# A change to a kernel

A Trainium2 kernel in Tile for eight cores. Each change is traced through the code before it is run; then its result is given, and at the end why.

## The inputs

From the reference program:

~~~python
D_MODEL = 1024
BATCH = 1
SEQ = 512
DEPTH = 2
CHUNK = 64
N_A_LAYERS = DEPTH // 2
N_B_LAYERS = DEPTH - N_A_LAYERS
EPS = 1e-6
SGU_BLOCK = 128
SGU_WIDTH = 2 * D_MODEL
SGU_GROUPS = 8
SGU_GROUP_DIM = SGU_WIDTH // SGU_GROUPS
N_HEADS = 16
HEAD_DIM = D_MODEL // N_HEADS
Q_BLOCK = 128
N_GROUPS = 4
EXPERTS_PER_GROUP = 8
N_EXPERTS = N_GROUPS * EXPERTS_PER_GROUP
TOP_K = 2
D_EXPERT = D_MODEL // 2
EXPERT_BLOCK = 128
kernel_name = "yoco_gmlp_fox_hmoe_trunk"
_drawn_inputs = setup_float32
def setup_float32(seed: int = 0) -> dict:
    key = jax.random.key(0)
    ks = jax.random.split(key, 32)
    def nrm(k, shape, scale):
        return jax.random.normal(k, shape, jnp.float32) * scale
    def gain(k, shape):
        return 1.0 + 0.02 * jax.random.normal(k, shape, jnp.float32)
    NA, NB, L = N_A_LAYERS, N_B_LAYERS, DEPTH
    return {
        "x": nrm(ks[0], (BATCH, SEQ, D_MODEL), 1.0),
        "a_norm": gain(ks[1], (NA, D_MODEL)),
        "a_w_in": nrm(ks[2], (NA, D_MODEL, 2 * SGU_WIDTH), D_MODEL ** -0.5),
        "a_b_in": nrm(ks[3], (NA, 2 * SGU_WIDTH), 0.01),
        "a_v_norm": gain(ks[4], (NA, SGU_WIDTH)),
        "a_w_s": nrm(ks[5], (NA, SGU_GROUPS, SGU_BLOCK, SGU_BLOCK), SGU_BLOCK ** -0.5),
        "a_b_s": gain(ks[6], (NA, SGU_GROUPS, SGU_BLOCK)),
        "a_w_out": nrm(ks[7], (NA, SGU_WIDTH, D_MODEL), SGU_WIDTH ** -0.5),
        "kv_norm": gain(ks[8], (D_MODEL,)),
        "kv_w": nrm(ks[9], (D_MODEL, 2 * D_MODEL + N_HEADS), D_MODEL ** -0.5),
        "kv_b_f": nrm(ks[10], (N_HEADS,), 0.01),
        "k_norm": gain(ks[11], (HEAD_DIM,)),
        "b_norm": gain(ks[12], (NB, D_MODEL)),
        "b_w_qg": nrm(ks[13], (NB, D_MODEL, 2 * D_MODEL), D_MODEL ** -0.5),
        "q_norm": gain(ks[14], (NB, HEAD_DIM)),
        "b_w_out": nrm(ks[15], (NB, D_MODEL, D_MODEL), D_MODEL ** -0.5),
        "m_norm": gain(ks[16], (L, D_MODEL)),
        "m_w_group": nrm(ks[17], (L, D_MODEL, N_GROUPS), D_MODEL ** -0.5),
        "m_b_group": nrm(ks[18], (L, N_GROUPS), 0.01),
        "m_w_expert": nrm(ks[19], (L, D_MODEL, N_EXPERTS), D_MODEL ** -0.5),
        "m_b_expert": nrm(ks[20], (L, N_EXPERTS), 0.01),
        "m_w1": nrm(ks[21], (L, N_EXPERTS, D_MODEL, D_EXPERT), D_MODEL ** -0.5),
        "m_w3": nrm(ks[22], (L, N_EXPERTS, D_MODEL, D_EXPERT), D_MODEL ** -0.5),
        "m_w2": nrm(ks[23], (L, N_EXPERTS, D_EXPERT, D_MODEL), D_EXPERT ** -0.5),
    }
def setup_float32(seed=0):
    import zlib
    import numpy as np
    out = dict(_drawn_inputs(seed))
    spreads = {}
    factors = {'a_b_in': 2.969,
     'kv_norm': 3.213,
     'kv_b_f': 8.0,
     'k_norm': 8.0,
     'b_norm': 4.08,
     'q_norm': 5.244,
     'm_b_group': 3.181,
     'm_b_expert': 3.165}
    for name, (base, spread) in spreads.items():
        noise = np.random.default_rng([zlib.crc32(name.encode()), seed]).standard_normal(out[name].shape)
        drawn = base * np.exp(spread * noise) if base else spread * noise
        out[name] = __import__('jax').numpy.asarray(drawn.astype(out[name].dtype))
    for name, factor in factors.items():
        out[name] = (out[name] * factor).astype(out[name].dtype)
    return out
def setup_inputs():
    return {k: jnp.asarray(v).astype(jnp.bfloat16) for k, v in setup_float32(0).items()}
~~~

## The kernel

This version passes the check below. Parts that the changes do not touch are left out, as marked.

~~~python
import concourse.tile as tile
import concourse.bass as bass
from concourse import mybir
from concourse.masks import make_identity
F32 = mybir.dt.float32
BF = mybir.dt.bfloat16
F16 = mybir.dt.float16
I32 = mybir.dt.int32
U32 = mybir.dt.uint32
ALU = mybir.AluOpType
ACT = mybir.ActivationFunctionType
AX = mybir.AxisListType
RG = [list(range(8))]
C = 80
EPS = 1e-6
def input_shard_spec():
    s = ("core_a", "core_b", "hbm")
    return {
        "m_w1": (None, s, None, None),
        "m_w3": (None, s, None, None),
        "m_w2": (None, s, None, None),
        "a_w_s": (None, s, None, None),
        "a_b_s": (None, s, None),
        "a_v_norm": (None, s),
    }
def kernel(tc, ins, outs):
    nc = tc.nc
    V, S, G, T, SP = nc.vector, nc.scalar, nc.gpsimd, nc.tensor, nc.sync
# ... lines 29 to 31 left out
    es = ExitStack()
    with es:
        cst = es.enter_context(tc.sbuf_pool(name="cst", bufs=1))
# ... lines 35 to 37 left out
        per = es.enter_context(tc.sbuf_pool(name="per", bufs=1))
        def psum(name, dt=F32):
            return ps.tile([128, 2048 // (4 if dt == F32 else 2)], dt, name=name, tag="ps")
        def a2a(dst, src, pattern, kind="rearrange"):
            with tc.collective(replica_groups=RG, shared_outs=[dst], sems=1) as cc:
                (recv,) = cc.sems
                inc = cc.remote_dma_broadcast_einops(dst, src, remote_sem=recv, **{kind: pattern})
                cc.wait_inc(recv, inc, acquire=[dst])
        phA = tc.sbuf_pool(name="phA", bufs=1)
        pa = phA.__enter__()
        x_sb = pa.tile([128, 4, 1024], BF, name="x_sb")
        VR = cst.tile([8, 128], BF, name="VR")
        S.dma_start(out=VR[:], in_=ins["a_norm"][0].rearrange("(a p) -> a p", p=128))
# ... lines 51 to 53 left out
        VL = cst.tile([34, 128], BF, name="VL")
        def rows(eng, t, r0, src, n):
            eng.dma_start(out=t[r0:r0 + n, :], in_=src.rearrange("(a p) -> a p", p=128))
        BR = cst.tile([1, 640], BF, name="BR")
        BL = cst.tile([1, 80], BF, name="BL")
        V.memset(BL[:], -1e30)
        win = pa.tile([128, 8, 512], BF, name="win")
        wi = ins["a_w_in"][0].rearrange("(a p) f -> p a f", p=128)
        SP.dma_start(out=win[:, :, 256:512], in_=wi[:, :, bass.ds(pid * 256 + 2048, 256)])
        VU = cst.tile([2, 128], BF, name="VU")
        SP.dma_start(out=VU[:], in_=ins["a_b_in"][0, bass.ds(pid * 256, 256)].rearrange("(a p) -> a p", p=128))
        SP.dma_start(out=BR[:, 0:256], in_=ins["a_b_in"][0:1, bass.ds(pid * 256 + 2048, 256)])
        S.dma_start(out=BR[:, 256:384], in_=ins["a_b_s"][0, 0:1, :])
        S.dma_start(out=BR[:, 384:640], in_=ins["a_v_norm"][0:1, :])
        SP.dma_start(out=win[:, :, 0:256], in_=wi[:, :, bass.ds(pid * 256, 256)])
        ws_sb = pa.tile([128, 128], BF, name="ws_sb")
        S.dma_start(out=ws_sb[:], in_=ins["a_w_s"][0, 0])
        xo = per.tile([128, 512], BF, name="xo")
        for n in range(2):
            SP.dma_start(out=xo[n * 64:(n + 1) * 64, :], in_=ins["x"][0, bass.ds(pid * 64, 64), n * 512:(n + 1) * 512])
        awo = [pa.tile([128, 8, 1024], BF, name=f"awo{h}") for h in range(2)]
        def load_awo(h):
            SP.dma_start(out=awo[h][:], in_=ins["a_w_out"][0, h * 1024:(h + 1) * 1024, :].rearrange("(a p) f -> p a f", p=128))
        load_awo(0)
        wr_raw = cst.tile([128, 2, 8, 40], BF, name="wr_raw")
        V.memset(wr_raw[:], 0.0)
        fzb = cst.tile([4, 1], BF, name="fzb")
# ... lines 81 to 93 left out
        for h in range(2):
            SP.dma_start(out=fzb[2 * h:2 * h + 2, :], in_=ins["kv_b_f"][bass.ds(pid * 2, 2)].unsqueeze(1))
        def gate(dst, src):
            G.tensor_copy(dst, src)
        def alloc_expert(l, e, pool):
            return dict(w1=pool.tile([128, 8, 512], BF, name=f"w1_{l}_{e}", tag="w1"),
                        w3=pool.tile([128, 8, 512], BF, name=f"w3_{l}_{e}", tag="w3"),
                        w2=pool.tile([128, 4, 1024], BF, name=f"w2_{l}_{e}", tag="w2"), l=l, e=e)
        def load_w(W, which, src):
            w = W[which]
            gate(w[0:1, 0, 0:1], src)
            SP.dma_start(out=w[:], in_=ins["m_" + which][W["l"], W["e"]].rearrange("(a p) f -> p a f", p=128))
        wall = per.tile([128, 8, 516], F16, name="wall")
        kvv = ins["kv_w"][:, :].rearrange("(a p) f -> p a f", p=128)
        qgv = ins["b_w_qg"][0].rearrange("(a p) f -> p a f", p=128)
        def load_attn(wk_raw, wq_raw):
            SP.dma_start(out=wk_raw[:, :, 0:128], in_=kvv[:, :, bass.ds(pid * 128, 128)])
            SP.dma_start(out=wk_raw[:, :, 128:256], in_=kvv[:, :, bass.ds(pid * 128 + 1024, 128)])
            SP.dma_start(out=wk_raw[:, :, 256:258], in_=kvv[:, :, bass.ds(pid * 2 + 2048, 2)])
            SP.dma_start(out=wq_raw[:, :, 0:128], in_=qgv[:, :, bass.ds(pid * 128, 128)])
            SP.dma_start(out=wq_raw[:, :, 128:256], in_=qgv[:, :, bass.ds(pid * 128 + 1024, 128)])
        idf = cst.tile([128, 128], F32, name="idf")
        ones_f = cst.tile([128, 128], F32, name="ones_f")
        V.memset(ones_f[:], 1.0)
        G.affine_select(out=idf[:], in_=ones_f[:], pattern=[[-1, 128]], compare_op=ALU.is_equal, fill=0.0, base=0, channel_multiplier=1)
        idb = cst.tile([128, 128], BF, name="idb")
        idh = cst.tile([128, 128], F16, name="idh")
        V.tensor_copy(idb[:], idf[:])
        V.tensor_copy(idh[:], idf[:])
        dup = cst.tile([64, 128], BF, name="dup")
        for h in range(2):
            V.tensor_copy(dup[:, h * 64:(h + 1) * 64], idf[0:64, 0:64])
        ones_b = cst.tile([128, 128], BF, name="ones_b")
        V.memset(ones_b[:], 1.0)
        hsum = cst.tile([128, 128], F32, name="hsum")
# ... lines 129 to 131 left out
        Lt = cst.tile([64, 128], BF, name="Lt")
        G.affine_select(out=Lt[:], in_=ones_b[0:64, :], pattern=[[0, 2], [1, 64]], compare_op=ALU.is_gt, fill=0.0, base=0, channel_multiplier=-1)
        negm = cst.tile([128, 128], BF, name="negm")
        zer = cst.tile([128, 128], BF, name="zer")
        V.memset(zer[:], 0.0)
        G.affine_select(out=negm[:], in_=zer[:], pattern=[[-1, 128]], compare_op=ALU.is_ge, fill=-1e30, base=0, channel_multiplier=1)
        ioc = cst.tile([128, 128], F16, name="ioc")
        iot = cst.tile([128, 32], F32, name="iot")
        G.iota(ioc[:], pattern=[[1, 128]], base=1, channel_multiplier=0, allow_small_or_imprecise_dtypes=True)
        G.iota(iot[:], pattern=[[1, 32]], base=0, channel_multiplier=0, allow_small_or_imprecise_dtypes=True)
        one4 = cst.tile([4, 512], F32, name="one4")
        V.memset(one4[:], 1.0)
        rowm = cst.tile([4, 1], F32, name="rowm")
        G.iota(rowm[:], pattern=[[0, 1]], base=0, channel_multiplier=1, allow_small_or_imprecise_dtypes=True)
        self_ = cst.tile([4, 2, 128], F32, name="self_")
        G.iota(self_[:], pattern=[[-1, 2], [0, 128]], base=0, channel_multiplier=1, allow_small_or_imprecise_dtypes=True)
        selb = cst.tile([4, 2, 128], F32, name="selb")
        V.tensor_scalar(out=selb[:], in0=self_[:], scalar1=2.0, scalar2=None, op0=ALU.is_equal)
        sel4 = cst.tile([4, 2, 128], F16, name="sel4")
        V.scalar_tensor_tensor(out=sel4[:], in0=self_[:], scalar=0.0, in1=selb[:], op0=ALU.is_equal, op1=ALU.add)
        V.tensor_scalar(out=rowm[:], in0=rowm[:], scalar1=2.0, scalar2=-1.0, op0=ALU.is_ge, op1=ALU.mult)
        epsc = cst.tile([128, 1], F32, name="epsc")
        V.memset(epsc[:], EPS)
        bd64 = cst.tile([128, 128], BF, name="bd64")
# ... lines 156 to 158 left out
        mhalf = cst.tile([128, 16], F32, name="mhalf")
# ... lines 160 to 162 left out
        vec = cst.tile([128, 46], F32, name="vec")
        V.tensor_copy(vec[:, 0:8], pv[:, 0:8])
        bcv = pa.tile([128, 512], F32, name="bcv")
        bc = cst.tile([128, 80], F32, name="bc")
        jk = cst.tile([128, 512], BF, name="jk")
        V.memset(jk[:], 0.0)
        def warm_pe(n):
            pj = psum("pj")
            for _ in range(n):
                T.matmul(pj[:], lhsT=idb[:], rhs=jk[:], start=True, stop=True)
        def rsqrt(dst, src, n, scale):
            V.tensor_scalar(out=dst, in0=src, scalar1=scale, scalar2=EPS, op0=ALU.mult, op1=ALU.add)
            G.tensor_tensor(out=dst, in0=dst, in1=mhalf[:, 0:n], op=ALU.pow)
        sq = pa.tile([128, 1024], BF, name="sq")
        ss = pa.tile([128, 4], F32, name="ss")
        rx = pa.tile([128, 4], F32, name="rx")
        xhi = pa.tile([128, 8, 512], F16, name="xhi")
        xlo = pa.tile([128, 8, 512], F16, name="xlo")
        W0 = [alloc_expert(0, e, wts) for e in range(3)]
        pz = [psum(f"pz{t}") for t in range(4)]
        def vmm(d):
            for t in range(4):
                for xx in (xhi, xlo):
                    T.matmul(pz[t][:, 0:256], lhsT=xx[:, d, t * 128:(t + 1) * 128], rhs=win[:, d, 256:512],
                             start=d == 0 and xx is xhi, stop=d == 7 and xx is xlo)
        warm_pe(6)
        for d in range(8):
# ... lines 190 to 209 left out
        vf = pa.tile([128, 4, 256], F32, name="vf")
        vss = pa.tile([128, 4], F32, name="vss")
# ... lines 212 to 215 left out
        vsr = pa.tile([128, 8, 4], F32, name="vsr")
# ... lines 217 to 220 left out
        uT = pa.tile([128, 2, 512], F32, name="uT")
        pu = []
        for j in range(2):
# ... lines 224 to 228 left out
            if j == 0:
                prb = psum("prb")
                for t in range(4):
                    dg = pa.tile([128, 128], F32, name="dg", tag="dg", bufs=2)
                    V.tensor_scalar(out=dg[:], in0=idf[:], scalar1=rx[:, t:t + 1], scalar2=None, op0=ALU.mult)
                    T.matmul(prb[:, t * 128:(t + 1) * 128], lhsT=ones_f[:], rhs=dg[:], start=True, stop=True)
                rb = pa.tile([128, 512], F32, name="rb")
# ... lines 236 to 240 left out
                wsT = pa.tile([128, 128], BF, name="wsT")
                V.tensor_copy(wsT[:], pw[:, 0:128])
                V.memset(wsT[64:128, 0:64], 0.0)
                bs4 = pa.tile([1, 4, 128], BF, name="bs4")
# ... lines 245 to 247 left out
        vst = pa.tile([128, 4], F32, name="vst")
        V.tensor_reduce(out=vst[:], in_=vsr[:].rearrange("p r f -> p f r"), axis=AX.X, op=ALU.add)
        rv = pa.tile([128, 4], F32, name="rv")
        rsqrt(rv[:], vst[:], 4, 1.0 / 2048)
        vhi = pa.tile([128, 4, 256], F16, name="vhi")
        vlo = pa.tile([128, 4, 256], F16, name="vlo")
# ... lines 254 to 256 left out
        V.tensor_tensor(out=uT[:, 1, :], in0=pu[1][:], in1=rb[:], op=ALU.mult)
        S.activation(out=uT[:, 1, :], in_=uT[:, 1, :], func=ACT.Gelu_apprx_tanh, bias=vec[:, 9:10])
        grs = []
        for j in range(2):
# ... lines 261 to 265 left out
            gs = pa.tile([128, 8, 2, 64], F16, name=f"gs{j}")
            t1 = pa.tile([128, 8, 64], F32, name="t1", tag="t1", bufs=2)
# ... lines 268 to 270 left out
            gr = pa.tile([128, 8, 2, 64], F16, name=f"gr{j}")
# ... lines 272 to 274 left out
        g = grs[1][0][0:1, 0, 0, 0:1]
        load_w(W0[0], "w1", g)
        load_w(W0[0], "w3", g)
        load_w(W0[0], "w2", g)
        warm_pe(7)
        pv2 = psum("pv2", BF)
        T.transpose(pv2[:, 0:34], VL[:], idb[0:34, 0:34])
# ... lines 282 to 285 left out
        wr = cst.tile([128, 2, 8, 40], F32, name="wr")
        for l in range(2):
            V.tensor_tensor(out=wr[:, l], in0=wr_raw[:, l], in1=vec[:, 28 + 8 * l:36 + 8 * l].unsqueeze(2).to_broadcast([128, 8, 40]), op=ALU.mult)
        fzf = cst.tile([4, 1], F32, name="fzf")
        V.tensor_copy(fzf[:], fzb[:])
        qg8 = cst.tile([128, 1], F32, name="qg8")
        V.tensor_scalar(out=qg8[:], in0=vec[:, 45:46], scalar1=0.125, scalar2=None, op0=ALU.mult)
        x1 = per.tile([128, 512], F32, name="x1")
# ... lines 294 to 302 left out
        V.tensor_tensor(out=x1[:], in0=po[:], in1=xo[:], op=ALU.add)
        phA.__exit__(None, None, None)
        def norm_row(xt, nm):
            pbp = per
            s1 = pbp.tile([128, 1], F32, name="s1" + nm, tag="s1", bufs=2)
            j1 = pbp.tile([128, 512], F32, name="j1" + nm, tag="j1", bufs=1)
            S.activation(out=j1[:], in_=xt[:], func=ACT.Square, accum_out=s1[:])
            p1 = psum("p1")
            T.matmul(p1[:, 0:1], lhsT=hsum[:], rhs=s1[:], start=True, stop=True)
            r1 = pbp.tile([128, 1], F32, name="r1" + nm, tag="r1", bufs=2)
            rsqrt(r1[:], p1[:, 0:1], 1, 1.0 / 1024)
            return r1
        raws = []
        def moe(l, xin, W, plan_h, plan_w, after):
            phM = tc.sbuf_pool(name=f"phM{l}", bufs=1)
            pbp = phM.__enter__()
            W = W + [alloc_expert(l, 3, pbp)]
            if l == 0:
                raws.append(pbp.tile([128, 8, 258], BF, name="wk_raw"))
                raws.append(pbp.tile([128, 8, 256], BF, name="wq_raw"))
# ... lines 323 to 327 left out
            hn = pbp.tile([128, 512], F16, name="hn" + nm, tag="hn")
            V.tensor_scalar(out=hn[:], in0=xin[:], scalar1=r1[:], scalar2=None, op0=ALU.mult)
            H = pbp.tile([128, 8, 512], F16, name="H" + nm, tag="H")
            a2a(H[:], hn[:], "R p f -> S p R f", "repeat")
# ... lines 332 to 335 left out
            xT = pbp.tile([128, 8, 64], F32, name="xT" + nm, tag="xT")
# ... lines 337 to 344 left out
            sm = pbp.tile([64, 512], F32, name="sm" + nm, tag="sm")
            L = sm[:, 0:40]
            V.scalar_tensor_tensor(out=L, in0=pl[0:64, 0:40], scalar=r1[0:64, :], in1=bc[0:64, bo:bo + 40], op0=ALU.mult, op1=ALU.add)
            t8g, t8e = sm[:, 40:48], sm[:, 48:56]
            ix = pbp.tile([64, 16], U32, name="ix" + nm, tag="ix")
# ... lines 350 to 375 left out
            Wd = pbp.tile([64, 32], F32, name="Wd" + nm, tag="Wd")
            V.tensor_tensor(out=Wd[:], in0=wda, in1=wdb, op=ALU.add)
            Wl = pbp.tile([64, 8, 4], F32, name="Wl" + nm, tag="Wl")
            a2a(Wl[:], Wd[:], "R p (S e) -> S p R e")
            plan_w(W, Wl[0:1, 0, 0:1])
            S.preload_act_table_set("silu_and_others")
            M = pbp.tile([64, 8, 4], BF, name="M" + nm, tag="M")
            V.tensor_scalar(out=M[:], in0=Wl[:], scalar1=0.0, scalar2=None, op0=ALU.is_gt)
            pp = psum("pp")
            T.matmul(pp[:, 0:32], lhsT=Lt[:], rhs=M[0:64].rearrange("p r e -> p (r e)"), start=True, stop=False, skip_group_check=True)
# ... lines 386 to 389 left out
            posm = pbp.tile([128, 8, 4], F16, name="posm" + nm, tag="posm")
            md = pbp.tile([128, 32], F32, name="md" + nm, tag="md")
            S.copy(md[:], pmd[:, 0:32])
            V.scalar_tensor_tensor(out=posm[:].rearrange("p r e -> p (r e)"), in0=pp[:, 0:32], scalar=1.0, in1=md[:], op0=ALU.add, op1=ALU.mult)
            P = pbp.tile([128, 8, 4, C], F16, name="P" + nm, tag="P")
            for q in range(4):
                rr = slice(2 * q, 2 * q + 2)
                V.tensor_tensor(out=P[:, rr].rearrange("p r e c -> p (r e) c"), in0=ioc[:, 0:C].unsqueeze(1).to_broadcast([128, 8, C]),
                                in1=posm[:, rr, :].rearrange("p r e -> p (r e)").unsqueeze(2).to_broadcast([128, 8, C]), op=ALU.is_equal)
            Wl16 = pbp.tile([64, 8, 4], F16, name="Wl16" + nm, tag="Wl16")
            G.tensor_copy(Wl16[:], Wl[:])
            xs = pbp.tile([128, 8, 4 * C], F16, name="xs" + nm, tag="xs")
            for jp in range(2):
                pgs = {(j, n): psum("pg") for j in (2 * jp, 2 * jp + 1) for n in range(2)}
                def gmm(j, R):
                    for n in range(2):
                        T.matmul(pgs[j, n][:, 0:4 * C], lhsT=H[n * 64:(n + 1) * 64, R, j * 128:(j + 1) * 128],
                                 rhs=P[n * 64:(n + 1) * 64, R].rearrange("p e c -> p (e c)"), start=R == 0, stop=R == 7)
# ... lines 408 to 418 left out
            ys, sws, wsls, hids = [], [], [], []
            def slot_prep(e):
                pws = psum("pws")
                for R in range(8):
                    T.matmul(pws[0:C, 0:1], lhsT=P[0:64, R, e, :], rhs=Wl16[0:64, R, e:e + 1], start=R == 0, stop=R == 7)
                wsl = pbp.tile([C, 1], F32, name="wsl" + nm, tag="wsl", bufs=4)
                V.tensor_copy(wsl[:], pws[0:C, 0:1])
                wsls.append(wsl)
                psw = psum("psw", F16)
                for R in range(8):
                    T.transpose(psw[0:C, R * 64:(R + 1) * 64], P[0:64, R, e, :], idh[0:64, 0:64])
                sw = pbp.tile([C, 512], F16, name="sw" + nm, tag="sw", bufs=4)
                V.tensor_copy(sw[:], psw[0:C, 0:512])
                sws.append(sw)
            def up(e):
                w1, w3 = W[e]["w1"], W[e]["w3"]
                p1, p3 = psum("ph1"), psum("ph3")
                for (pw_, w) in ((p1, w1), (p3, w3)):
                    for h in range(4):
                        for d in range(8):
                            T.matmul(pw_[:, h * C:(h + 1) * C], lhsT=w[:, d, h * 128:(h + 1) * 128], rhs=xs[:, d, e * C:(e + 1) * C], start=d == 0, stop=d == 7)
                sl = pbp.tile([128, 4 * C], F32, name="sl" + nm, tag="sl", bufs=2)
                S.activation(out=sl[:], in_=p1[:, 0:4 * C], func=ACT.Silu)
                hid = pbp.tile([128, 4, C], F16, name="hid" + nm, tag="hid", bufs=2)
                V.tensor_tensor(out=hid[:].rearrange("p a c -> p (a c)"), in0=p3[:, 0:4 * C], in1=sl[:], op=ALU.mult)
                hids.append(hid)
            def down(e):
                w2 = W[e]["w2"]
                y = pbp.tile([C, 1024], F16, name="y" + nm, tag="y", bufs=4)
                for n in range(2):
                    py = psum("py")
                    for h in range(4):
                        T.matmul(py[0:C, :], lhsT=hids[e][:, h, :], rhs=w2[:, h, n * 512:(n + 1) * 512], start=h == 0, stop=h == 3)
                    if n == 0:
                        S.activation(out=y[:, 0:512], in_=py[0:C, :], func=ACT.Copy, scale=wsls[e][:])
                    else:
                        V.tensor_scalar(out=y[:, 512:1024], in0=py[0:C, :], scalar1=wsls[e][:], scalar2=None, op0=ALU.mult)
                ys.append(y)
            slot_prep(0)
            up(0)
            slot_prep(1)
            up(1)
            down(0)
            slot_prep(2)
            up(2)
            mxt = pbp.tile([128, 1], F32, name="mxt" + nm, tag="mxt")
# ... lines 465 to 472 left out
            nri = pbp.tile([1, 1], I32, name="nri" + nm, tag="nri")
# ... lines 474 to 476 left out
            down(1)
            slot_prep(3)
            up(3)
            down(2)
            down(3)
            part = pbp.tile([128, 8, 512], F16, name="part" + nm, tag="part")
            for R in range(8):
                pc = psum("pc")
                for e in range(4):
                    for n in range(2):
                        T.matmul(pc[n * 64:(n + 1) * 64, :], lhsT=sws[e][:, R * 64:(R + 1) * 64], rhs=ys[e][:, n * 512:(n + 1) * 512], start=e == 0, stop=e == 3)
                if R % 2 == 0:
                    S.copy(part[:, R, :], pc[:])
                else:
                    V.tensor_copy(part[:, R, :], pc[:])
            nrv = nc.values_load(nri[0:1, 0:1], min_val=0, max_val=4, skip_runtime_bounds_check_because="a sum of four 0/1 flags")
            W3 = W[3]
            with tc.For_i(0, nrv, 1) as it:
                V.tensor_scalar(out=posm[:], in0=posm[:], scalar1=-float(C), scalar2=None, op0=ALU.add)
                with tc.For_i(0, 4, 1) as e:
                    for w in ("w1", "w3", "w2"):
                        SP.dma_start(out=W3[w][:], in_=ins["m_" + w][l, bass.ds(e, 1)].rearrange("o (a p) f -> p (o a) f", p=128))
                    Pf = P[:].rearrange("p r e c -> p (r e c)")[:, 0:1024].rearrange("p (r c) -> p r c", r=8)
                    V.tensor_tensor(out=Pf, in0=ioc[:].unsqueeze(1).to_broadcast([128, 8, 128]),
                                    in1=posm[:, :, bass.ds(e, 1)].to_broadcast([128, 8, 128]), op=ALU.is_equal)
                    wle = pbp.tile([64, 8], F16, name="wle" + nm, tag="wle")
                    V.tensor_copy(wle[:], Wl[:, :, bass.ds(e, 1)].rearrange("p r o -> p (r o)"))
                    xg = pbp.tile([128, 1024], F16, name="xg" + nm, tag="xg")
# ... lines 505 to 518 left out
                    slx = pbp.tile([128, 512], F32, name="slx" + nm, tag="slx")
                    S.activation(out=slx[:], in_=q1[:], func=ACT.Silu)
                    hx = pbp.tile([128, 512], F16, name="hx" + nm, tag="hx")
# ... lines 522 to 525 left out
                    hxT = pbp.tile([128, 512], F16, name="hxT" + nm, tag="hxT")
# ... lines 527 to 530 left out
                    wsx = pbp.tile([128, 1], F32, name="wsx" + nm, tag="wsx")
# ... lines 532 to 541 left out
                    for R in range(8):
# ... lines 543 to 545 left out
                        V.tensor_tensor(out=part[:, R, :], in0=pcx[:], in1=part[:, R, :], op=ALU.add)
                V.tensor_scalar(out=posm[:], in0=posm[:], scalar1=float(C) - 128.0, scalar2=None, op0=ALU.add)
            pr = pbp.tile([128, 8, 512], F16, name="pr" + nm, tag="pr")
            a2a(pr[:], part[:], "R p S f -> S p R f")
# ... lines 550 to 558 left out
            after(pr[0:1, 0, 0:1])
            warm_pe(9)
            px2 = psum("px2")
            for R in range(8):
                T.matmul(px2[:], lhsT=idh[:], rhs=pr[:, R, :], start=R == 0, stop=R == 7)
            xout = per.tile([128, 512], F32 if l == 0 else BF, name=f"xo{l}")
            V.tensor_tensor(out=xout[:], in0=px2[:], in1=xin[:], op=ALU.add)
            phM.__exit__(None, None, None)
            return xout
        cst_thr = cst.tile([1, 4], F32, name="cst_thr")
        G.iota(cst_thr[:], pattern=[[128, 4]], base=C, channel_multiplier=0, allow_small_or_imprecise_dtypes=True)
        def plan_end(g):
            pass
        def plan_h0(W, g):
            pass
        def plan_w0(W, g):
            for e in (1, 2, 3):
                for w in ("w1", "w3", "w2"):
                    load_w(W[e], w, g)
            gate(raws[0][0:1, 0, 0:1], g)
            load_attn(*raws)
        W1 = []
        def after0(g):
            W1.extend(alloc_expert(1, e, wts) for e in range(3))
            load_w(W1[0], "w1", g)
# ... lines 584 to 586 left out
        pbp = phB.__enter__()
        bwo = pbp.tile([128, 8, 1024], BF, name="bwo")
        xn = pbp.tile([128, 512], F16, name="xn")
        V.tensor_scalar(out=xn[:], in0=x2[:], scalar1=r2[:], scalar2=None, op0=ALU.mult)
# ... lines 591 to 593 left out
        xts = pbp.tile([128, 512], F16, name="xts")
        V.tensor_copy(xts[:], pxt[:, 0:512])
        XT = pbp.tile([128, 8, 8, 64], F16, name="XT")
# ... lines 597 to 599 left out
        SP.dma_start(out=bwo[:], in_=ins["b_w_out"][0].rearrange("(a p) f -> p a f", p=128))
        g = XT[0:1, 0, 0, 0:1]
        load_w(W1[0], "w3", g)
        load_w(W1[0], "w2", g)
        load_w(W1[1], "w1", g)
        S.preload_act_table_set("natural_log_exp_and_others")
        ncum = pbp.tile([4, 512], F16, name="ncum")
        def proj(name, c0, m):
            p = psum(name)
            for a in range(8):
                j, n = a // 2, a % 2
                T.matmul(p[0:m, :].rearrange("p (r q) -> p r q", r=8), lhsT=wall[:, n * 4 + j, c0:c0 + m], rhs=XT[:, :, a, :], start=a == 0, stop=a == 7)
            return p
# ... lines 613 to 615 left out
        fz = pbp.tile([4, 512], F32, name="fz")
        fa = pbp.tile([4, 512], F32, name="fa")
        nl = pbp.tile([4, 512], F32, name="nl")
        V.tensor_scalar(out=fz[:], in0=pf[0:4, :], scalar1=fzf[:], scalar2=-1.0, op0=ALU.add, op1=ALU.mult)
        V.scalar_tensor_tensor(out=fa[:], in0=fz[:], scalar=-1.0, in1=fz[:], op0=ALU.mult, op1=ALU.max)
        S.activation(out=fa[:], in_=fa[:], func=ACT.Exp, scale=-1.0)
        S.activation(out=fa[:], in_=fa[:], func=ACT.Ln, bias=1.0)
        V.scalar_tensor_tensor(out=nl[:], in0=fz[:], scalar=0.0, in1=fa[:], op0=ALU.max, op1=ALU.add)
        V.tensor_tensor_scan(out=fz[:], data0=one4[:], data1=nl[:], initial=0.0, op0=ALU.mult, op1=ALU.add)
        V.tensor_copy(ncum[:], fz[:])
        V.scalar_tensor_tensor(out=ncum[:], in0=ncum[:], scalar=rowm[:], in1=fz[:], op0=ALU.mult, op1=ALU.add)
        qT = pbp.tile([128, 512], F16, name="qT")
        kT = pbp.tile([128, 512], F16, name="kT")
        for dst, p, gc, sc_ in ((kT, pk, 44, 1.0), (qT, pq, 45, 0.125)):
            sqb = pbp.tile([128, 512], BF, name="sqb", tag="sqb", bufs=2)
# ... lines 631 to 633 left out
            rr = pbp.tile([128, 512], F32, name="rr", tag="rr", bufs=2)
# ... lines 635 to 637 left out
        vv = pbp.tile([128, 4, 128], F16, name="vv")
# ... lines 639 to 645 left out
        oT = pbp.tile([128, 8, 64], F16, name="oT")
        blocks = [(i, h) for i in range(4) for h in range(2)]
        st = [dict() for _ in blocks]
        def stA(b):
            i, h = blocks[b]
            K = (i + 1) * 128
            hp = slice(h * 64, (h + 1) * 64)
            pS = st[b]["pS"] = psum("pS")
            T.matmul(pS[:, 0:K], lhsT=sel4[:, h, :], rhs=ncum[:, 0:K], start=True, stop=False, skip_group_check=True)
            T.matmul(pS[:, i * 128:K], lhsT=idb[:], rhs=negm[:], start=False, stop=False, skip_group_check=True)
            T.matmul(pS[:, 0:K], lhsT=qT[hp, i * 128:(i + 1) * 128], rhs=kT[hp, 0:K], start=False, stop=True, skip_group_check=True)
        def stB1(b):
            i, h = blocks[b]
            K = (i + 1) * 128
            pS = st[b]["pS"]
            nmx = st[b]["nmx"] = pbp.tile([128, 3], F32, name="nmx", tag="nmx", bufs=8)
            V.tensor_reduce(out=nmx[:, 0:1], in_=pS[:, 0:K], axis=AX.X, op=ALU.max, negate=True)
            Pp = st[b]["Pp"] = pbp.tile([128, 512], F16, name="Pp", tag="Pp", bufs=4)
            S.activation(out=Pp[:, 0:K], in_=pS[:, 0:K], func=ACT.Exp, bias=nmx[:, 0:1], accum_out=nmx[:, 1:2])
        def stB2(b):
            i, h = blocks[b]
            K = (i + 1) * 128
            nmx, Pp = st[b]["nmx"], st[b]["Pp"]
            V.reciprocal(nmx[:, 2:3], nmx[:, 1:2])
            V.tensor_scalar(out=Pp[:, 0:K], in0=Pp[:, 0:K], scalar1=nmx[:, 2:3], scalar2=None, op0=ALU.mult)
        def stC(b):
            i, h = blocks[b]
            K = (i + 1) * 128
            Pp = st[b]["Pp"]
            pT = psum("pT", F16)
            for kk in range(i + 1):
                T.transpose(pT[:, kk * 128:(kk + 1) * 128], Pp[:, kk * 128:(kk + 1) * 128], idh[:])
            PT = st[b]["PT"] = pbp.tile([128, 512], F16, name="PT", tag="PT", bufs=4)
            S.copy(PT[:, 0:K], pT[:, 0:K])
        def stD(b):
            i, h = blocks[b]
            hp = slice(h * 64, (h + 1) * 64)
            if h == 0:
                st[b]["pO"] = psum("pO")
            pO = st[b - h]["pO"]
            for kk in range(i + 1):
                T.matmul(pO[hp, 0:128], lhsT=vv[:, kk, hp], rhs=st[b]["PT"][:, kk * 128:(kk + 1) * 128], start=kk == 0, stop=kk == i)
            if h == 1:
                V.tensor_tensor(out=oT[:, 2 * i:2 * i + 2, :].rearrange("p a q -> p (a q)"), in0=pO[:, 0:128], in1=gt[:, i * 128:(i + 1) * 128], op=ALU.mult)
        gt = pbp.tile([128, 512], F32, name="gt")
        gu = pbp.tile([128, 512], F32, name="gu")
# ... lines 692 to 711 left out
        oR = pbp.tile([128, 8, 64], F16, name="oR")
# ... lines 713 to 716 left out
        for R in range(8):
            for n in range(2):
                T.matmul(pw3[n * 64:(n + 1) * 64, :], lhsT=oR[:, R, :], rhs=bwo[:, R, n * 512:(n + 1) * 512], start=R == 0, stop=R == 7)
        x3 = per.tile([128, 512], F32, name="x3")
        V.tensor_tensor(out=x3[:], in0=pw3[:], in1=x2[:], op=ALU.add)
        phB.__exit__(None, None, None)
        def plan_w1(W, g):
            load_w(W[1], "w2", g)
            for e in (2, 3):
                for w in ("w1", "w3", "w2"):
                    load_w(W[e], w, g)
        x4 = moe(1, x3, W1, plan_h0, plan_w1, plan_end)
        pbp = es.enter_context(tc.sbuf_pool(name="phC", bufs=1))
        fin = pbp.tile([128, 8, 512], BF, name="fin")
        a2a(fin[:], x4[:], "R p f -> S p R f", "repeat")
        for n in range(2):
            SP.dma_start(out=out[0, :, n * 512:(n + 1) * 512].rearrange("(r p) f -> p r f", p=64), in_=fin[n * 64:(n + 1) * 64, :, :])
~~~

## The check

Each version is built for the chip and then run in the instruction-level simulator with its race detector on. The run must end, and the outputs must be finite and agree with the reference within bounds. A version can fail by a data race, a semaphore race, a deadlock, NaN or inf, wrong values, a read of memory that it has not written, or a refusal by the build. The simulator fills memory that was never written with NaN and refuses most reads of bytes that still belong to an earlier tile. Tile gives a tile its slot at its first write; tiles of one tag take their slots in the order in which the code first writes them, while other ready work may be reordered; a deadlock over slots is found when the kernel is built.

## Change 1, to the kernel above

~~~diff
--- before.py
+++ after.py
@@ -99,9 +99,10 @@
             return dict(w1=pool.tile([128, 8, 512], BF, name=f"w1_{l}_{e}", tag="w1"),
                         w3=pool.tile([128, 8, 512], BF, name=f"w3_{l}_{e}", tag="w3"),
                         w2=pool.tile([128, 4, 1024], BF, name=f"w2_{l}_{e}", tag="w2"), l=l, e=e)
-        def load_w(W, which, src):
+        def load_w(W, which, src=None):
             w = W[which]
-            gate(w[0:1, 0, 0:1], src)
+            if src is not None:
+                gate(w[0:1, 0, 0:1], src)
             SP.dma_start(out=w[:], in_=ins["m_" + which][W["l"], W["e"]].rearrange("(a p) f -> p a f", p=128))
         wall = per.tile([128, 8, 516], F16, name="wall")
         kvv = ins["kv_w"][:, :].rearrange("(a p) f -> p a f", p=128)
@@ -116,6 +117,8 @@
         ones_f = cst.tile([128, 128], F32, name="ones_f")
         V.memset(ones_f[:], 1.0)
         G.affine_select(out=idf[:], in_=ones_f[:], pattern=[[-1, 128]], compare_op=ALU.is_equal, fill=0.0, base=0, channel_multiplier=1)
+        jk = cst.tile([128, 512], BF, name="jk")
+        V.memset(jk[:], 0.0)
         idb = cst.tile([128, 128], BF, name="idb")
         idh = cst.tile([128, 128], F16, name="idh")
         V.tensor_copy(idb[:], idf[:])
@@ -164,8 +167,13 @@
         V.tensor_copy(vec[:, 0:8], pv[:, 0:8])
         bcv = pa.tile([128, 512], F32, name="bcv")
         bc = cst.tile([128, 80], F32, name="bc")
-        jk = cst.tile([128, 512], BF, name="jk")
-        V.memset(jk[:], 0.0)
+        mask3 = cst.tile([128, 3, 4], F32, name="mask3")
+        V.memset(mask3[:], 0.0)
+        for t in range(2):
+            for q in range(2):
+                V.memset(mask3[q * 64:(q + 1) * 64, t, 2 * t + q:2 * t + q + 1], 1.0)
+        for e in range(4):
+            V.memset(mask3[e * 32:(e + 1) * 32, 2, e:e + 1], 1.0)
         def warm_pe(n):
             pj = psum("pj")
             for _ in range(n):
@@ -185,7 +193,7 @@
                 for xx in (xhi, xlo):
                     T.matmul(pz[t][:, 0:256], lhsT=xx[:, d, t * 128:(t + 1) * 128], rhs=win[:, d, 256:512],
                              start=d == 0 and xx is xhi, stop=d == 7 and xx is xlo)
-        warm_pe(6)
+        warm_pe(4)
         for d in range(8):
             pt = psum("ptx", BF)
             for t in range(4):
@@ -274,8 +282,8 @@
             a2a(grs[j][0][:], grs[j][1][:], "R p S a q -> S p R a q")
         g = grs[1][0][0:1, 0, 0, 0:1]
         load_w(W0[0], "w1", g)
-        load_w(W0[0], "w3", g)
-        load_w(W0[0], "w2", g)
+        load_w(W0[0], "w3")
+        load_w(W0[0], "w2")
         warm_pe(7)
         pv2 = psum("pv2", BF)
         T.transpose(pv2[:, 0:34], VL[:], idb[0:34, 0:34])
@@ -328,6 +336,9 @@
             hn = pbp.tile([128, 512], F16, name="hn" + nm, tag="hn")
             V.tensor_scalar(out=hn[:], in0=xin[:], scalar1=r1[:], scalar2=None, op0=ALU.mult)
             H = pbp.tile([128, 8, 512], F16, name="H" + nm, tag="H")
+            P = pbp.tile([128, 8, 384], F16, name="P" + nm, tag="P")
+            acc = pbp.tile([128, 8, 512], F16, name="acc" + nm, tag="acc")
+            hids = [pbp.tile([128, 4, 96], F16, name=f"hid{e}" + nm, tag=f"hid{e}") for e in range(4)]
             a2a(H[:], hn[:], "R p f -> S p R f", "repeat")
             plan_h(W, H[0:1, 0, 0:1])
             px = psum("px")
@@ -377,8 +388,11 @@
             V.tensor_tensor(out=Wd[:], in0=wda, in1=wdb, op=ALU.add)
             Wl = pbp.tile([64, 8, 4], F32, name="Wl" + nm, tag="Wl")
             a2a(Wl[:], Wd[:], "R p (S e) -> S p R e")
-            plan_w(W, Wl[0:1, 0, 0:1])
             S.preload_act_table_set("silu_and_others")
+            G.memset(P[:, :, 256:384], 0.0)
+            for e in range(4):
+                G.memset(hids[e][:, :, C:96], 0.0)
+            V.memset(acc[:], 0.0)
             M = pbp.tile([64, 8, 4], BF, name="M" + nm, tag="M")
             V.tensor_scalar(out=M[:], in0=Wl[:], scalar1=0.0, scalar2=None, op0=ALU.is_gt)
             pp = psum("pp")
@@ -391,20 +405,29 @@
             md = pbp.tile([128, 32], F32, name="md" + nm, tag="md")
             S.copy(md[:], pmd[:, 0:32])
             V.scalar_tensor_tensor(out=posm[:].rearrange("p r e -> p (r e)"), in0=pp[:, 0:32], scalar=1.0, in1=md[:], op0=ALU.add, op1=ALU.mult)
-            P = pbp.tile([128, 8, 4, C], F16, name="P" + nm, tag="P")
+            for hf in range(2):
+                rr = slice(4 * hf, 4 * hf + 4)
+                G.tensor_tensor(out=P[:, rr, 256:384].rearrange("p r (e c) -> p r e c", e=4)[:, :, :, 0:16],
+                                in0=ioc[:, 64:80].unsqueeze(1).unsqueeze(1).to_broadcast([128, 4, 4, 16]),
+                                in1=posm[:, rr, :].unsqueeze(3).to_broadcast([128, 4, 4, 16]), op=ALU.is_equal)
             for q in range(4):
                 rr = slice(2 * q, 2 * q + 2)
-                V.tensor_tensor(out=P[:, rr].rearrange("p r e c -> p (r e) c"), in0=ioc[:, 0:C].unsqueeze(1).to_broadcast([128, 8, C]),
-                                in1=posm[:, rr, :].rearrange("p r e -> p (r e)").unsqueeze(2).to_broadcast([128, 8, C]), op=ALU.is_equal)
+                V.tensor_tensor(out=P[:, rr, 0:256].rearrange("p r (e c) -> p r e c", e=4), in0=ioc[:, 0:64].unsqueeze(1).unsqueeze(1).to_broadcast([128, 2, 4, 64]),
+                                in1=posm[:, rr, :].unsqueeze(3).to_broadcast([128, 2, 4, 64]), op=ALU.is_equal)
             Wl16 = pbp.tile([64, 8, 4], F16, name="Wl16" + nm, tag="Wl16")
             G.tensor_copy(Wl16[:], Wl[:])
+            plan_w(W, Wl[0:1, 0, 0:1])
             xs = pbp.tile([128, 8, 4 * C], F16, name="xs" + nm, tag="xs")
             for jp in range(2):
                 pgs = {(j, n): psum("pg") for j in (2 * jp, 2 * jp + 1) for n in range(2)}
                 def gmm(j, R):
                     for n in range(2):
-                        T.matmul(pgs[j, n][:, 0:4 * C], lhsT=H[n * 64:(n + 1) * 64, R, j * 128:(j + 1) * 128],
-                                 rhs=P[n * 64:(n + 1) * 64, R].rearrange("p e c -> p (e c)"), start=R == 0, stop=R == 7)
+                        pv_ = pgs[j, n][:, 0:4 * C].rearrange("p (e c) -> p e c", e=4)
+                        np_ = slice(n * 64, (n + 1) * 64)
+                        T.matmul(pv_[:, :, 0:64], lhsT=H[np_, R, j * 128:(j + 1) * 128], rhs=P[np_, R, 0:256].rearrange("p (e c) -> p e c", e=4),
+                                 start=R == 0, stop=R == 7, skip_group_check=True)
+                        T.matmul(pv_[:, :, 64:80], lhsT=H[np_, R, j * 128:(j + 1) * 128], rhs=P[np_, R, 256:384].rearrange("p (e c) -> p e c", e=4)[:, :, 0:16],
+                                 start=False, stop=R == 7, skip_group_check=True)
                 if jp == 0:
                     for R in range(8):
                         for j in (0, 1):
@@ -416,19 +439,22 @@
                 for j in (2 * jp, 2 * jp + 1):
                     S.activation(out=xs[:, j, :], in_=pgs[j, 0][:, 0:4 * C], func=ACT.Copy, scale=vec[:, g0 + j:g0 + j + 1])
                     V.tensor_scalar(out=xs[:, 4 + j, :], in0=pgs[j, 1][:, 0:4 * C], scalar1=vec[:, g0 + 4 + j:g0 + 5 + j], scalar2=None, op0=ALU.mult)
-            ys, sws, wsls, hids = [], [], [], []
-            def slot_prep(e):
+            wsl = pbp.tile([128, 3], F32, name="wsl" + nm, tag="wsl")
+            wsm = pbp.tile([128, 3, 4], F32, name="wsm" + nm, tag="wsm")
+            sws, ys = [], []
+            def prep_w():
                 pws = psum("pws")
-                for R in range(8):
-                    T.matmul(pws[0:C, 0:1], lhsT=P[0:64, R, e, :], rhs=Wl16[0:64, R, e:e + 1], start=R == 0, stop=R == 7)
-                wsl = pbp.tile([C, 1], F32, name="wsl" + nm, tag="wsl", bufs=4)
-                V.tensor_copy(wsl[:], pws[0:C, 0:1])
-                wsls.append(wsl)
+                for t in range(3):
+                    for R in range(8):
+                        T.matmul(pws[:, 4 * t:4 * t + 4], lhsT=P[0:64, R, t * 128:(t + 1) * 128], rhs=Wl16[0:64, R, :], start=R == 0, stop=R == 7)
+                V.tensor_tensor(out=wsm[:].rearrange("p t e -> p (t e)"), in0=pws[:, 0:12], in1=mask3[:].rearrange("p t e -> p (t e)"), op=ALU.mult)
+                V.tensor_reduce(out=wsl[:], in_=wsm[:], axis=AX.X, op=ALU.add)
+            def prep_s(t):
                 psw = psum("psw", F16)
                 for R in range(8):
-                    T.transpose(psw[0:C, R * 64:(R + 1) * 64], P[0:64, R, e, :], idh[0:64, 0:64])
-                sw = pbp.tile([C, 512], F16, name="sw" + nm, tag="sw", bufs=4)
-                V.tensor_copy(sw[:], psw[0:C, 0:512])
+                    T.transpose(psw[:, R * 64:(R + 1) * 64], P[0:64, R, t * 128:(t + 1) * 128], idh[0:64, 0:64])
+                sw = pbp.tile([128, 512], F16, name="sw" + nm, tag="sw", bufs=3)
+                V.tensor_copy(sw[:], psw[:, 0:512])
                 sws.append(sw)
             def up(e):
                 w1, w3 = W[e]["w1"], W[e]["w3"]
@@ -439,28 +465,33 @@
                             T.matmul(pw_[:, h * C:(h + 1) * C], lhsT=w[:, d, h * 128:(h + 1) * 128], rhs=xs[:, d, e * C:(e + 1) * C], start=d == 0, stop=d == 7)
                 sl = pbp.tile([128, 4 * C], F32, name="sl" + nm, tag="sl", bufs=2)
                 S.activation(out=sl[:], in_=p1[:, 0:4 * C], func=ACT.Silu)
-                hid = pbp.tile([128, 4, C], F16, name="hid" + nm, tag="hid", bufs=2)
-                V.tensor_tensor(out=hid[:].rearrange("p a c -> p (a c)"), in0=p3[:, 0:4 * C], in1=sl[:], op=ALU.mult)
-                hids.append(hid)
-            def down(e):
-                w2 = W[e]["w2"]
-                y = pbp.tile([C, 1024], F16, name="y" + nm, tag="y", bufs=4)
+                V.tensor_tensor(out=hids[e][:, :, 0:C], in0=p3[:, 0:4 * C].rearrange("p (a c) -> p a c", a=4), in1=sl[:].rearrange("p (a c) -> p a c", a=4), op=ALU.mult)
+            def down(t):
+                y = pbp.tile([128, 1024], F16, name="y" + nm, tag="y", bufs=3)
                 for n in range(2):
                     py = psum("py")
                     for h in range(4):
-                        T.matmul(py[0:C, :], lhsT=hids[e][:, h, :], rhs=w2[:, h, n * 512:(n + 1) * 512], start=h == 0, stop=h == 3)
+                        if t < 2:
+                            for q in range(2):
+                                e = 2 * t + q
+                                T.matmul(py[q * 64:(q + 1) * 64, :], lhsT=hids[e][:, h, 0:64], rhs=W[e]["w2"][:, h, n * 512:(n + 1) * 512], start=h == 0, stop=h == 3)
+                        else:
+                            for e in range(4):
+                                T.matmul(py[e * 32:(e + 1) * 32, :], lhsT=hids[e][:, h, 64:96], rhs=W[e]["w2"][:, h, n * 512:(n + 1) * 512], start=h == 0, stop=h == 3,
+                                         tile_position=(0, e * 32))
                     if n == 0:
-                        S.activation(out=y[:, 0:512], in_=py[0:C, :], func=ACT.Copy, scale=wsls[e][:])
+                        S.activation(out=y[:, 0:512], in_=py[:], func=ACT.Copy, scale=wsl[:, t:t + 1])
                     else:
-                        V.tensor_scalar(out=y[:, 512:1024], in0=py[0:C, :], scalar1=wsls[e][:], scalar2=None, op0=ALU.mult)
+                        V.tensor_scalar(out=y[:, 512:1024], in0=py[:], scalar1=wsl[:, t:t + 1], scalar2=None, op0=ALU.mult)
                 ys.append(y)
-            slot_prep(0)
+            prep_w()
+            prep_s(0)
             up(0)
-            slot_prep(1)
+            prep_s(1)
             up(1)
+            prep_s(2)
+            up(2)
             down(0)
-            slot_prep(2)
-            up(2)
             mxt = pbp.tile([128, 1], F32, name="mxt" + nm, tag="mxt")
             mx = mxt[:]
             V.tensor_reduce(out=mx, in_=posm[:].rearrange("p r e -> p (r e)"), axis=AX.X, op=ALU.max)
@@ -474,21 +505,9 @@
             V.tensor_scalar(out=thr, in0=cst_thr[:], scalar1=mx1, scalar2=None, op0=ALU.is_lt)
             V.tensor_reduce(out=cntf, in_=thr, axis=AX.X, op=ALU.add)
             V.tensor_copy(nri[:], cntf)
+            up(3)
             down(1)
-            slot_prep(3)
-            up(3)
             down(2)
-            down(3)
-            part = pbp.tile([128, 8, 512], F16, name="part" + nm, tag="part")
-            for R in range(8):
-                pc = psum("pc")
-                for e in range(4):
-                    for n in range(2):
-                        T.matmul(pc[n * 64:(n + 1) * 64, :], lhsT=sws[e][:, R * 64:(R + 1) * 64], rhs=ys[e][:, n * 512:(n + 1) * 512], start=e == 0, stop=e == 3)
-                if R % 2 == 0:
-                    S.copy(part[:, R, :], pc[:])
-                else:
-                    V.tensor_copy(part[:, R, :], pc[:])
             nrv = nc.values_load(nri[0:1, 0:1], min_val=0, max_val=4, skip_runtime_bounds_check_because="a sum of four 0/1 flags")
             W3 = W[3]
             with tc.For_i(0, nrv, 1) as it:
@@ -496,7 +515,7 @@
                 with tc.For_i(0, 4, 1) as e:
                     for w in ("w1", "w3", "w2"):
                         SP.dma_start(out=W3[w][:], in_=ins["m_" + w][l, bass.ds(e, 1)].rearrange("o (a p) f -> p (o a) f", p=128))
-                    Pf = P[:].rearrange("p r e c -> p (r e c)")[:, 0:1024].rearrange("p (r c) -> p r c", r=8)
+                    Pf = P[:].rearrange("p r c -> p (r c)")[:, 0:1024].rearrange("p (r c) -> p r c", r=8)
                     V.tensor_tensor(out=Pf, in0=ioc[:].unsqueeze(1).to_broadcast([128, 8, 128]),
                                     in1=posm[:, :, bass.ds(e, 1)].to_broadcast([128, 8, 128]), op=ALU.is_equal)
                     wle = pbp.tile([64, 8], F16, name="wle" + nm, tag="wle")
@@ -543,10 +562,22 @@
                         pcx = psum("pcx")
                         for n in range(2):
                             T.matmul(pcx[n * 64:(n + 1) * 64, :], lhsT=hx[:, R * 64:(R + 1) * 64], rhs=xg[:, n * 512:(n + 1) * 512], start=True, stop=True)
-                        V.tensor_tensor(out=part[:, R, :], in0=pcx[:], in1=part[:, R, :], op=ALU.add)
+                        V.tensor_tensor(out=acc[:, R, :], in0=pcx[:], in1=acc[:, R, :], op=ALU.add)
                 V.tensor_scalar(out=posm[:], in0=posm[:], scalar1=float(C) - 128.0, scalar2=None, op0=ALU.add)
-            pr = pbp.tile([128, 8, 512], F16, name="pr" + nm, tag="pr")
-            a2a(pr[:], part[:], "R p S f -> S p R f")
+            part = [pbp.tile([128, 8, 256], F16, name=f"part{hf}" + nm, tag=f"part{hf}") for hf in range(2)]
+            pr = [pbp.tile([128, 8, 256], F16, name=f"pr{hf}" + nm, tag=f"pr{hf}") for hf in range(2)]
+            xout = per.tile([128, 512], F32 if l == 0 else BF, name=f"xo{l}")
+            for hf in range(2):
+                for R2 in range(4):
+                    pc = psum("pc")
+                    for rr in range(2):
+                        R = 2 * R2 + rr
+                        for t in range(3):
+                            for n in range(2):
+                                c0 = n * 512 + hf * 256
+                                T.matmul(pc[n * 64:(n + 1) * 64, rr * 256:(rr + 1) * 256], lhsT=sws[t][:, R * 64:(R + 1) * 64], rhs=ys[t][:, c0:c0 + 256], start=t == 0, stop=t == 2)
+                    V.tensor_tensor(out=part[hf][:, 2 * R2:2 * R2 + 2, :], in0=pc[:].rearrange("p (r f) -> p r f", r=2), in1=acc[:, 2 * R2:2 * R2 + 2, hf * 256:(hf + 1) * 256], op=ALU.add)
+                a2a(pr[hf][:], part[hf][:], "R p S f -> S p R f")
             if l == 0:
                 wk_raw, wq_raw = raws
                 for d in range(8):
@@ -556,17 +587,23 @@
                     V.tensor_scalar(out=wall[:, d, 128:384], in0=wk_raw[:, d, 0:256], scalar1=kn, scalar2=None, op0=ALU.mult)
                     V.tensor_scalar(out=wall[:, d, 0:128], in0=wq_raw[:, d, 0:128], scalar1=bn, scalar2=None, op0=ALU.mult)
                     V.tensor_scalar(out=wall[:, d, 384:512], in0=wq_raw[:, d, 128:256], scalar1=bn, scalar2=None, op0=ALU.mult)
-            after(pr[0:1, 0, 0:1])
-            warm_pe(9)
+            warm_pe(5)
             px2 = psum("px2")
-            for R in range(8):
-                T.matmul(px2[:], lhsT=idh[:], rhs=pr[:, R, :], start=R == 0, stop=R == 7)
-            xout = per.tile([128, 512], F32 if l == 0 else BF, name=f"xo{l}")
-            V.tensor_tensor(out=xout[:], in0=px2[:], in1=xin[:], op=ALU.add)
+            for hf in range(2):
+                cs = slice(hf * 256, (hf + 1) * 256)
+                for R in range(8):
+                    T.matmul(px2[:, cs], lhsT=idh[:], rhs=pr[hf][:, R, :], start=R == 0, stop=R == 7)
+                V.tensor_tensor(out=xout[:, cs], in0=px2[:, cs], in1=xin[:, cs], op=ALU.add)
+                if l == 1:
+                    a2a(fin[hf][:], xout[:, cs], "R p f -> S p R f", "repeat")
+                    for n in range(2):
+                        (SP if n == 0 else S).dma_start(out=out[0, :, n * 512 + hf * 256:n * 512 + (hf + 1) * 256].rearrange("(r p) f -> p r f", p=64), in_=fin[hf][n * 64:(n + 1) * 64, :, :])
+            after(pr[1][0:1, 0, 0:1])
             phM.__exit__(None, None, None)
             return xout
         cst_thr = cst.tile([1, 4], F32, name="cst_thr")
         G.iota(cst_thr[:], pattern=[[128, 4]], base=C, channel_multiplier=0, allow_small_or_imprecise_dtypes=True)
+        fin = [per.tile([128, 8, 256], BF, name=f"fin{hf}") for hf in range(2)]
         def plan_end(g):
             pass
         def plan_h0(W, g):
@@ -574,8 +611,7 @@
         def plan_w0(W, g):
             for e in (1, 2, 3):
                 for w in ("w1", "w3", "w2"):
-                    load_w(W[e], w, g)
-            gate(raws[0][0:1, 0, 0:1], g)
+                    load_w(W[e], w, g if (e, w) == (1, "w1") else None)
             load_attn(*raws)
         W1 = []
         def after0(g):
@@ -599,9 +635,9 @@
         gate(bwo[0:1, 0, 0:1], XT[0:1, 0, 0, 0:1])
         SP.dma_start(out=bwo[:], in_=ins["b_w_out"][0].rearrange("(a p) f -> p a f", p=128))
         g = XT[0:1, 0, 0, 0:1]
-        load_w(W1[0], "w3", g)
-        load_w(W1[0], "w2", g)
-        load_w(W1[1], "w1", g)
+        load_w(W1[0], "w3")
+        load_w(W1[0], "w2")
+        load_w(W1[1], "w1")
         S.preload_act_table_set("natural_log_exp_and_others")
         ncum = pbp.tile([4, 512], F16, name="ncum")
         def proj(name, c0, m):
@@ -724,10 +760,5 @@
             load_w(W[1], "w2", g)
             for e in (2, 3):
                 for w in ("w1", "w3", "w2"):
-                    load_w(W[e], w, g)
+                    load_w(W[e], w)
         x4 = moe(1, x3, W1, plan_h0, plan_w1, plan_end)
-        pbp = es.enter_context(tc.sbuf_pool(name="phC", bufs=1))
-        fin = pbp.tile([128, 8, 512], BF, name="fin")
-        a2a(fin[:], x4[:], "R p f -> S p R f", "repeat")
-        for n in range(2):
-            SP.dma_start(out=out[0, :, n * 512:(n + 1) * 512].rearrange("(r p) f -> p r f", p=64), in_=fin[n * 64:(n + 1) * 64, :, :])
~~~

### Trace

1. The hunks in order.
- `load_w` takes an optional `src`.
- `jk` moves up; `mask3` [128,3,4] F32 is new in `cst`. `warm_pe` counts change.
- `W0[0]` "w3" and "w2" lose their gates.
- `P` becomes [128,8,384]; `acc` [128,8,512] F16 and four `hids` [128,4,96] are new in `phM`.
- Memsets of pad columns and `acc`; `plan_w` moves later; `P` is built in two parts.
- `gmm` writes two column sets per PSUM tile.
- `prep_w`, `prep_s`, `up` and `down` pack 4×80 slots into three 128-row tiles.
- The first combine goes, and the overflow loop adds into `acc`.
- `part` and `pr` split into two halves, with two exchanges.
- `fin` moves to `per` as two halves, stored from inside `moe`; `phC` goes.
- More gates go in `plan_w0`, `plan_w1` and the attention phase.

2. Do ungated loads lose an ordering? In `load_w` the DMA itself becomes the first write of `w`. Tile records it against the slot's earlier readers and against `up`/`down`. The gate only delayed the load. `raws` likewise are first written by `load_attn`, whose destination columns 0:258 and 0:256 cover both tiles. Nothing unwritten is read.

3. Does the split `P` hold the same one-hot? `ioc` has base 1, so `ioc[:, 0:64]` is 1..64 and `ioc[:, 64:80]` is 65..80. Expert e has columns 64e..64e+63 and 256+32e..256+32e+15. `G.memset(P[:, :, 256:384], 0.0)` fills the 16 pad columns per expert before the G compare, and overlapping writes to one tile are tracked. The loops cover `rr` 0:4 and 4:8 on G, and 0:2 to 6:8 on V, so all eight R are written. The operands are in SBUF, as GpSimd requires.

4. Does the second matmul in `gmm` accumulate on stale data? At R=0 the first has `start=True` and writes columns 80e..80e+63. By the Trainium skill's page on PSUM, that flag clears the bits of the whole bank over the written quadrants. The second, `start=False`, therefore overwrites 80e+64..80e+79 at R=0 and adds for R=1..7. At R=7 both end. n=0 and n=1 use different row tiles but different `psum("pg")` tiles, hence different banks. The values match the old 320 columns.

5. Are the weights per slot right? `prep_w` runs t=0,1,2, each a complete group in `pws[:, 4t:4t+4]`. A later start clears bits of finished groups only. For t=0, rows 0:64 belong to expert 0 and 64:128 to expert 1; `mask3` sets columns 0 and 1 there. For t=1 the columns are 2 and 3. For t=2, row block 32e has column e. The sum over the last axis leaves the right weight, and pad rows yield zero. V reads one PSUM input.

6. Does `down` mix groups in one bank? For t=0, q=0 writes partitions 0-63 and q=1 writes 64-127: separate quadrants, so interleaved starts do not clear one another. For t=2, e=0..3 write 0-31, 32-63, 64-95 and 96-127, one quadrant each, with `tile_position=(0, e * 32)` matching the output start. `hids[e][:, h, 64:96]` reads 64:80 from `up` and 80:96 from the G memset. All are written first. All four w2 tiles must be live at once here.

7. Does the overflow loop destroy what the later combine needs? It rewrites `P`, `posm` and `W3`. The combine reads `sws[0..2]`, `ys[0..2]` and `acc`, with three buffers for each of the first two. `up(3)`, `down(1)` and `down(2)` precede the loop. `acc` was zeroed and collects `pcx`, and `part[hf]` adds it. In the combine, rr=0 finishes t=2 before rr=1 starts, so the bank-wide clear is harmless. The column offset n·512+hf·256 is consistent for hf=0 and 1.

8. Is the ending in order? `fin` is bound before either `moe` call. `xout[:, cs]` is written, then exchanged, then `fin[hf]` is stored by two queues; `acquire=[dst]` covers the read. hf=0 and 1 cover each row's 512 columns per n.

9. Does it fit in SBUF? Growth is large: `fin` 8192, `acc` 8192, `P` +1024, `hids` +1792, `mask3` 64, `sw` −1024, `y` −2048, weight tiles −32. That is 16160 bytes per partition at once. The base needs adding up.

10. Bytes while `phM0` is open, padded to 32.
- `cst`: 16480 with `mask3`.
- `per`: `xo` 1024, `wall` 8256, `x1` 2048, `xo0` 2048, `xo1` 1024, `x3` 2048, norm tiles 2176 (the three names share the tags `s1`, `j1` and `r1`), `fin` 8192; 26816.
- `wts`: its `bufs` line is left out. Three experts' tiles under tags w1, w3, w2 at 8192 each give 73728 with three buffers. With two, step 6 could not hold four w2 tiles at once, since `phM` supplies only the fourth.
- `phM0`: fourth expert 24576, raws 8224, `hn` 1024, `H` 8192, `xT` and `sm` 4096, small early tiles 640, `P` 6144, `acc` 8192, `hids` 3072, `xs` 5120, `sw` 3072, `sl` 2560, `y` 6144, loop tiles 6144, `part` 8192, `pr` 8192, small late ones 224; 103808.

The sum is 220832 bytes.

11. What is the limit? The Trainium skill's page on SBUF gives 224 KiB active and about 208 KiB usable after the 16 KiB descriptor scratch. The version before comes to 220832 − 16160 = 204672, under it by about 8,200, in agreement with its passing. The new total is over by about 8,000. If the scratch were not reserved, 229376 would leave 8544 spare. No printed line drops it, and the left-out lines could only add tiles.

12. Dataflow, PSUM groups and write-before-read close in steps 2 to 8; the riskiest of these, the column-tiled `down(2)`, closes on separate quadrants. The space total does not close: `fin` in `per` and `acc` in `phM` exceed the usable 208 KiB at build time, before any run. The doubt is the unseen `wts` line and the exact reserve. The forecast is that the build refuses for lack of space.

Verdict before the run: the build refuses it (chance of passing: 40 in 100).

### Result

The version was refused by the build.

~~~text
AssertionError: tensor_tensor on nc.gpsimd: is_equal with in0 dt.float16, in1 dt.float16 and out dt.float16 has no Pool-engine datapath: with a floating-point out the Pool engine runs only pow, or add, subtract and mult on floating-point inputs (neuron-cc: NCC_IBIR766 "the Pool engine only supports pow/add/subtract/mult for float TensorTensor", or NCC_IXCG966 / NCC_IXCG083 when in0 is a 32- or 64-bit integer); use nc.vector.tensor_tensor
~~~

## Trying a fix

The message says that the Pool engine has no datapath for `is_equal` with float16 inputs and a float16 output; for a floating-point output it allows only pow, add, subtract and mult. In the new `for hf in range(2)` loop, `G.tensor_tensor` compares `ioc[:, 64:80]` with `posm`, both F16, and writes `P[:, rr, 256:384]`, also F16. That added call set the fault off, since the old `P` was compared wholly on `V`. A repair must keep the same one-hot columns on an engine that runs the compare. Moving this one call to `nc.vector`, as the message advises, keeps the split layout that the packed slots need. The other printed `G.tensor_tensor`, in `rsqrt`, uses pow, which the message allows; all other printed tensor_tensor compares are already on `V`.

~~~diff
--- before.py
+++ after.py
@@ -408,5 +408,5 @@
             for hf in range(2):
                 rr = slice(4 * hf, 4 * hf + 4)
-                G.tensor_tensor(out=P[:, rr, 256:384].rearrange("p r (e c) -> p r e c", e=4)[:, :, :, 0:16],
+                V.tensor_tensor(out=P[:, rr, 256:384].rearrange("p r (e c) -> p r e c", e=4)[:, :, :, 0:16],
                                 in0=ioc[:, 64:80].unsqueeze(1).unsqueeze(1).to_broadcast([128, 4, 4, 16]),
                                 in1=posm[:, rr, :].unsqueeze(3).to_broadcast([128, 4, 4, 16]), op=ALU.is_equal)
~~~

The call keeps its operands and its write after the pad memset, which Tile orders across the two engines. The neighbouring `V` compare already has the same pattern of three free dimensions. No tile is added, so the patch brings no space of its own. The main risk is a hidden second refusal: the trace's total of 220832 bytes fits 229376 but not about 212,800, and the build stopped before that could show. Chance of passing: 62 in 100.

The patched version was refused by the build.

~~~text
ValueError: Not enough space for pool "phA" with 96.78125 kb per partition, max_allocated=0 in MemoryType.SB. There was 93.5625 kb per partition left
Pool allocated at kernel.py:47
~~~

### A second try, on top of the first

The compare refusal is gone; the space fault it hid now shows. `phA` needs 96.78125 kb and 93.5625 are left, 3.21875 short. `cst` and `per` already stand beside it, and the change put `fin`, 8 kb, into `per`, used only in the last `moe` call. Out of `per`, it leaves 101.5625 kb. Step 10's 103808 bytes for `phM0` are 101.375 kb, which left-out tiles could easily overrun. So a repair needs two things. `fin` goes into `phM1`, where the 8224 bytes of `raws` are absent. `part`, 8 kb in both layers, takes the slot of `H`, whose last reader is likely in the overflow loop. Both exchanges and both stores stay split in halves, as the change intended.

~~~diff
--- before.py
+++ after.py
@@ -565,7 +565,9 @@
                         V.tensor_tensor(out=acc[:, R, :], in0=pcx[:], in1=acc[:, R, :], op=ALU.add)
                 V.tensor_scalar(out=posm[:], in0=posm[:], scalar1=float(C) - 128.0, scalar2=None, op0=ALU.add)
-            part = [pbp.tile([128, 8, 256], F16, name=f"part{hf}" + nm, tag=f"part{hf}") for hf in range(2)]
+            part = pbp.tile([128, 2, 8, 256], F16, name="part" + nm, tag="H")
             pr = [pbp.tile([128, 8, 256], F16, name=f"pr{hf}" + nm, tag=f"pr{hf}") for hf in range(2)]
             xout = per.tile([128, 512], F32 if l == 0 else BF, name=f"xo{l}")
+            if l == 1:
+                fin = [pbp.tile([128, 8, 256], BF, name=f"fin{hf}") for hf in range(2)]
             for hf in range(2):
                 for R2 in range(4):
@@ -577,6 +579,6 @@
                                 c0 = n * 512 + hf * 256
                                 T.matmul(pc[n * 64:(n + 1) * 64, rr * 256:(rr + 1) * 256], lhsT=sws[t][:, R * 64:(R + 1) * 64], rhs=ys[t][:, c0:c0 + 256], start=t == 0, stop=t == 2)
-                    V.tensor_tensor(out=part[hf][:, 2 * R2:2 * R2 + 2, :], in0=pc[:].rearrange("p (r f) -> p r f", r=2), in1=acc[:, 2 * R2:2 * R2 + 2, hf * 256:(hf + 1) * 256], op=ALU.add)
-                a2a(pr[hf][:], part[hf][:], "R p S f -> S p R f")
+                    V.tensor_tensor(out=part[:, hf, 2 * R2:2 * R2 + 2, :], in0=pc[:].rearrange("p (r f) -> p r f", r=2), in1=acc[:, 2 * R2:2 * R2 + 2, hf * 256:(hf + 1) * 256], op=ALU.add)
+                a2a(pr[hf][:], part[:, hf], "R p S f -> S p R f")
             if l == 0:
                 wk_raw, wq_raw = raws
@@ -604,5 +606,4 @@
         cst_thr = cst.tile([1, 4], F32, name="cst_thr")
         G.iota(cst_thr[:], pattern=[[128, 4]], base=C, channel_multiplier=0, allow_small_or_imprecise_dtypes=True)
-        fin = [per.tile([128, 8, 256], BF, name=f"fin{hf}") for hf in range(2)]
         def plan_end(g):
             pass
~~~

`phA` then has 101.5625 kb for 96.78125. `phM0` comes to about 93.4 kb by step 10, and `phM1` to about the same, since `fin` replaces `raws`. Tile holds the first write of `part` until the accesses of `H` are over. The risks are a left-out later use of `H`, which would deadlock over its slot, and a fault in the packed matmuls or the exchanges that no run has reached yet. Chance of passing: 69 in 100.

The patched version passed the check.

The run confirms both cures, the compare on `V` and the smaller `per`; the patched version was not run on a chip. It gives up the compare on Pool beside `V`'s, and `part` must now wait for the last use of `H`, a guess at left-out lines. "So a repair needs two things" is not shown: the message asks only for space before `phA`, which moving `fin` supplies. Sharing the slot was not run alone.

## Why change 1 failed

Two rules decide the case. The first, which comes from the first message, limits Pool's tensor_tensor with a floating-point output to a few arithmetic operations. In the version before, every one-hot compare stood on the Vector engine, which kept it legal.

The second fault was space: a pool must fit in what the pools already open leave. `phA` opens early, while `cst`, `per` and `wts` stand, and `per` keeps its tiles through the whole kernel. Any tile added to `per` under a tag of its own is therefore taken from `phA` as well, even a tile that is first written in the last layer. The version before had no `fin` in `per`. It opened `phC` for it after `phA`, `phM` and `phB` had closed.

On a chip. The build refuses this version, so no program exists and nothing reaches a chip.

The trace in hindsight. The refusal was foreseen, but its first cause was missed. Step 3 met the deciding line and closed it with "The operands are in SBUF, as GpSimd requires". That is true of the memory; the operation and dtypes were left untested.

Steps 9 to 12 were right that the change asks for too much space, and `fin` in `per` was part of it. Step 10 added up only the moment when `phM0` is open. The pool that failed was `phA`, which opens before `phM0`, and no step summed it.

The absolute totals hold. Step 10's `cst`, `per` and `wts` make 117024 bytes, and the second message leaves 95808 beside them. Together that is 212832, in agreement with the about 208 KiB of step 11. Against the measured 95808, step 10's 103808 for `phM0` would also be too much, by 8000, but no run reached that pool before `fin` was moved.

To carry over. When a change moves an elementwise operation from the Vector engine to GpSimd, check the operation and the dtypes against what Pool's tensor_tensor accepts, as well as where the operands live. When it moves a tile into a pool that stays open for the whole kernel, add up every phase that opens beside that pool, the earliest included, and not only the phase that uses the tile.
